# A change to a kernel

A Trainium2 kernel in Tile. Each change is traced through the code before it is run; then its result is given, and at the end why.

## The inputs

From the reference program:

~~~python
D_MODEL = 1024
BATCH = 1
SEQ = 512
DEPTH = 2
GRID_W = 64
CTX_LEN = 256
N_MIXERS = 2
GLA_HEADS = 4
GLA_DK = D_MODEL // 2
GLA_DV = D_MODEL
GLA_DK_HEAD = GLA_DK // GLA_HEADS
GLA_DV_HEAD = GLA_DV // GLA_HEADS
GLA_LOW_RANK = 16
GLA_GATE_NORM = 16.0
GLA_CHUNK = 64
ROPE_BASE = 10000.0
NA_HEADS = 16
NA_HEAD_DIM = D_MODEL // NA_HEADS
NA_KH = 8
NA_KW = 16
D_FF = 2816
CONV_W = 3
EPS = 1e-6
BLOCK = 128
MLA_HEADS = 8
MLA_NOPE = 64
MLA_ROPE = 32
MLA_V = 64
MLA_Q_RANK = 384
MLA_KV_RANK = 256
SB_HEADS = 8
SB_DIM = 64
RET_HEADS = 8
RET_DK = 64
RET_DV = 64
BRANCH_WIDTH = 512
N_BRANCH = 3
D_FF_2 = 4 * D_MODEL
IN_SIZES = (MLA_Q_RANK, MLA_KV_RANK, MLA_ROPE,
            SB_HEADS * SB_DIM, SB_HEADS * SB_DIM, SB_HEADS * SB_DIM,
            RET_HEADS * RET_DK, RET_HEADS * RET_DK, RET_HEADS * RET_DV, RET_HEADS * RET_DV,
            N_BRANCH * D_MODEL)
D_IN = sum(IN_SIZES)
_drawn_inputs = setup_inputs
def setup_inputs(seed=0):
    out = dict(first_inputs(seed))
    for name, value in second_inputs(seed + 1).items():
        if name != "x":
            out[name + "_2"] = value
    return out
def setup_inputs(seed=0):
    import zlib
    import numpy as np
    out = dict(_drawn_inputs(seed))
    spreads = {}
    factors = {'norm1_g': 4.853,
     'norm2_g': 4.669,
     'ffn_conv_b': 7.171,
     'gla_a_b': 4.37,
     'gla_norm_g': 8.0,
     'na_rpb': 8.0,
     'norm_mix_g_2': 2.799,
     'mla_q_norm_g_2': 8.0,
     'mla_kv_norm_g_2': 8.0,
     'ret_norm_g_2': 6.805,
     'final_norm_g_2': 8.12,
     'norm_mlp_g_2': 5.118}
    for name, (base, spread) in spreads.items():
        noise = np.random.default_rng([zlib.crc32(name.encode()), seed]).standard_normal(out[name].shape)
        drawn = base * np.exp(spread * noise) if base else spread * noise
        out[name] = __import__('jax').numpy.asarray(drawn.astype(out[name].dtype))
    for name, factor in factors.items():
        out[name] = (out[name] * factor).astype(out[name].dtype)
    return out
~~~

## The kernel

This version passes the check below. Parts that the changes do not touch are left out, as marked.

~~~python
from contextlib import ExitStack
import numpy as np
import concourse.bass as bass
import concourse.tile as tile
from concourse import mybir
F32 = mybir.dt.float32
F32R = mybir.dt.float32r
U32 = mybir.dt.uint32
I32 = mybir.dt.int32
AF = mybir.ActivationFunctionType
ALU = mybir.AluOpType
AX = mybir.AxisListType
PSUM = bass.MemoryType.PSUM
P = 128
NL = 512
NC = 256
NT = NL + NC
KD = 8
EPS = 1e-6
NEG = -1.0e30
VEC = {}
CON = {}
def _vec_layout():
    off = 0
    for name, n in (
        ("norm1_g", 16), ("norm2_g", 16), ("final_g", 8),
        ("conv_w", 2 * 3 * 22), ("conv_b", 2 * 22), ("gla_norm_g", 2),
        ("norm_mix_g", 16), ("mla_q_norm_g", 6), ("mla_kv_norm_g", 4),
# ... lines 29 to 34 left out
def _con_layout():
    off = 0
    for name, n in (
        ("ident", P), ("ones", P), ("invr", 1), ("invm", 1), ("sgr", 1), ("sgm", 1), ("pio2", 1),
# ... lines 39 to 42 left out
        off += n
    return off
NCON = _con_layout()
# ... lines 46 to 51 stand in the diff
    row, col = i[:, None], i[None, :]
    c = np.zeros((P, NCON), np.float32)
    def put(name, a):
        o, n = CON[name]
        c[:, o:o + n] = a
    put("ident", np.eye(P))
# ... lines 58 to 80 left out
    pos = np.where((i < 64)[:, None], (t // 64)[None, :], (t % 64)[None, :]).astype(np.float32)
# ... lines 82 to 84 left out
    r, cq = i // 16, i % 16
# ... lines 86 to 115 left out
def _lay_out(inp):
# ... lines 117 to 150 left out
    a2 = np.zeros((64, 512), np.float32)
# ... lines 152 to 156 left out
    for l in range(2):
        out[f"ffn_in{l}"] = _wt(g["ffn_w_in"][l], 8, P)
        wo = g["ffn_w_out"][l]
        c0 = 0
# ... lines 161 to 170 left out
    for l in range(2):
        w = g["w_in_2"][l]
        pe = w[:, 640:672]
        sw = np.concatenate([pe[:, 16:], pe[:, :16]], 1)
# ... lines 175 to 188 left out
class Net:
    def __init__(self, tc, io):
        self.tc, self.nc, self.io = tc, tc.nc, io
        self.tap = lambda name, ap: None
    def sb(self, pool, shape, tag, bufs=1, dt=F32):
        return pool.tile(list(shape), dt, tag=tag, bufs=bufs, name=tag)
    def s2(self):
        return self.ps.tile([P, 1024], F32, tag="s2", bufs=2, name="s2")
    def mm(self):
        return self.ps.tile([P, 512], F32, tag="mm", bufs=self.nmm, name="mm")
    def con(self, name):
        o, n = CON[name]
        if o >= NCON0:
            b, t = self.cst2
            return t[:, o - b:o - b + n]
        return self.cst[:, o:o + n]
# ... lines 205 to 210 left out
        o, _ = VEC[name]
        return self.vecs[:, o + j:o + j + n]
    def weight(self, src, n):
        nc = self.nc
        st = self.W.tile([P, 1024], F32, tag="wst", bufs=2, name="wst")
        nc.sync.dma_start(out=st[:, :n], in_=src)
        hi = self.W.tile([P, 1024], F32R, tag="whi", bufs=3, name="whi")
        lo = self.W.tile([P, 1024], F32R, tag="wlo", bufs=3, name="wlo")
        nc.scalar.activation(out=hi[:, :n], in_=st[:, :n], func=AF.Copy)
        nc.vector.tensor_tensor(out=lo[:, :n], in0=st[:, :n], in1=hi[:, :n].bitcast(F32), op=ALU.subtract)
        return hi, lo
    def split(self, hi, lo, src):
        self.nc.scalar.activation(out=hi, in_=src, func=AF.Copy)
        self.nc.vector.tensor_tensor(out=lo, in0=src, in1=hi.bitcast(F32), op=ALU.subtract)
    def mm3(self, outs, whi, wlo, xs, first, last):
        nc = self.nc
        for o, (xh, xl) in zip(outs, xs):
            nc.tensor.matmul(o, whi, xh, start=first, stop=False)
        for o, (xh, xl) in zip(outs, xs):
            nc.tensor.matmul(o, whi, xl, start=False, stop=False)
        for o, (xh, xl) in zip(outs, xs):
            nc.tensor.matmul(o, wlo, xh, start=False, stop=last)
    def setup(self, ctx):
        tc, nc, io = self.tc, self.nc, self.io
        ent = ctx.enter_context
        self.C = ent(tc.tile_pool(name="const", bufs=1))
        self.W = ent(tc.tile_pool(name="wts", bufs=1))
# ... lines 238 to 241 left out
    def rstd(self, out, acc, n, feats):
        nc = self.nc
        ps = self.mm() if n <= 512 else self.s2()
        for o in range(0, n, 512):
            e = min(n, o + 512)
            nc.tensor.matmul(ps[:, o:e], self.con("ones"), acc[:, o:e], start=True, stop=True)
        nc.scalar.activation(out=out[:, :n], in_=ps[:, :n], func=AF.Ln, scale=1.0 / feats, bias=self.eps)
        nc.scalar.activation(out=out[:, :n], in_=out[:, :n], func=AF.Exp, scale=-0.5)
    def ada(self, sg):
        nc, io = self.nc, self.io
        ps = self.mm()
        for kc in range(KD):
            for half in range(2):
                st = self.W.tile([P, 1024], F32, tag="wst", bufs=2, name="wst")
# ... lines 256 to 260 left out
        t = self.W.tile([P, 1024], F32, tag="wst", bufs=2, name="wst")
# ... lines 262 to 275 left out
        acc = self.sb(pool, [P, NT], *tags["acc"])
# ... lines 277 to 280 left out
                sq = self.sb(pool, [P, NT], *tags["sq"])
# ... lines 282 to 284 left out
    def modulate(self, pool, x, gs, sh, shoff, hh, hl, parts, tags, perm=False):
        nc = self.nc
        lo, hi = min(p[0] for p in parts), max(p[1] for p in parts)
        acc = self.sumsq(pool, x, KD, lo, hi, tags)
        rs = self.sb(pool, [P, NT], *tags["rs"])
        self.rstd(rs[:, lo:hi], acc[:, lo:hi], hi - lo, 1024)
        for j in range(KD):
            t = self.sb(pool, [P, NT], *tags["sq"])
# ... lines 293 to 308 left out
        nc, io = self.nc, self.io
# ... lines 310 to 320 left out
    def gla(self, x, hh, hl, y, pool):
        nc, io = self.nc, self.io
# ... lines 323 to 327 left out
        a2 = pool.tile([64, 512], F32, name="a2")
# ... lines 329 to 332 left out
        whi, wlo = self.weight(io["gla_a1"][0, 0], 512)
# ... lines 334 to 341 left out
        def proj(piece):
            whi, wlo = self.weight(io["gla_qkr"][piece, 0], 1024)
            pl, pc = self.mm(), self.mm()
            for k in range(KD):
                self.mm3([pl, pc[:, :NC]], whi[:, P * k:P * k + P], wlo[:, P * k:P * k + P], xs[k], k == 0, k == KD - 1)
            return pl, pc
        def chunks(t):
            return t.rearrange("p (n c) -> p n c", c=P)
        for h in range(4):
            qk = self.sb(pool, [P, 2, NT], "qk", 2)
# ... lines 352 to 390 left out
            for ln, hw in enumerate(LEVELS):
                nb = NT // (2 * hw)
                E = self.sb(pool, [P, 2, NT], "E", 3)
# ... lines 394 to 433 left out
            F = []
# ... lines 435 to 449 left out
                    nc.tensor.transpose(tp[:, n * P:n * P + P], f[:, 1, n * P:n * P + P], self.con("ident"))
# ... lines 451 to 496 left out
        nc, io = self.nc, self.io
        gate = self.mod[sg]
# ... lines 499 to 515 left out
    def ffn(self, l, x, hh, hl, sg, pool, parts):
        nc, io = self.nc, self.io
        lo, hi = min(p[0] for p in parts), max(p[1] for p in parts)
        mod = self.mod[sg]
        def proj(piece):
            outs = [self.mm() for _ in parts]
            whi, wlo = self.weight(io[f"ffn_in{l}"][piece, 0], 1024)
            for k in range(KD):
                self.mm3([o[:, :b - a] for o, (a, b, r) in zip(outs, parts)], whi[:, P * k:P * k + P],
                         wlo[:, P * k:P * k + P], [(hh[:, k, a:b], hl[:, k, a:b]) for a, b, r in parts],
                         k == 0, k == KD - 1)
            return outs
        c0 = 0
        for s, cnt in enumerate(SEGS):
            hid = []
            for n in range(c0, c0 + cnt):
                cv = self.sb(pool, [P, NT], "cv", 2)
                w0, w1, w2 = (self.vec("conv_w", 66 * l + 22 * i + n) for i in range(3))
                for o, (a, b, r) in zip(proj(n), parts):
                    nc.scalar.activation(out=cv[:, a:b], in_=o[:, :b - a], func=AF.Identity, scale=w1,
                                         bias=self.vec("conv_b", 22 * l + n))
# ... lines 537 to 549 left out
    def na(self, x, hh, hl, yh, yl, pool):
        nc, io = self.nc, self.io
# ... lines 552 to 557 left out
        for p in range(8):
# ... lines 559 to 573 left out
            if p % 2 == 0:
                v = self.sb(pool, [P, 6, 256], "v", 2)
                w2 = [self.weight(io["na_v"][p // 2, i], 1024) for i in range(2)]
                for n2 in range(3):
                    pv = self.mm()
                    for m in range(2):
                        n = 2 * n2 + m
                        for j in range(KD):
# ... lines 582 to 584 left out
                            xh, xl = hh[:, j, n * P:n * P + P], hl[:, j, n * P:n * P + P]
# ... lines 586 to 591 left out
            for e in range(2):
                h = 2 * p + e
                raw = self.sb(pool, [P, 8, 48], "rpb", 2)
                src = io["na_rpb"]
# ... lines 596 to 605 left out
                R = slice(64 * e, 64 * e + 64)
                for b in range(4):
# ... lines 608 to 613 left out
                    S = self.sb(pool, [P, 384], "S", 2)
                    m = self.sb(pool, [P, 4], "m", 4)
                    nc.vector.tensor_tensor_reduce(out=S[:, :w], in0=s[:, :w],
                                                   in1=bm[:, BO[b]:BO[b] + cnt].rearrange("p d i j -> p (d i j)"),
                                                   op0=ALU.add, op1=ALU.max, scale=1.0, scalar=-3.0e38,
                                                   accum_out=m[:, 0:1])
# ... lines 620 to 622 left out
                    pt = self.sb(pool, [P, 640], "P", 2)
                    nc.scalar.activation(out=pt[:, :w], in_=S[:, :w], func=AF.Exp, bias=m[:, 0:1], accum_out=m[:, 2:3])
                    nc.scalar.activation(out=pt[:, w:w + NC], in_=s[:, 512:768], func=AF.Exp, bias=m[:, 0:1],
                                         accum_out=m[:, 3:4])
                    nc.vector.tensor_tensor(out=m[:, 2:3], in0=m[:, 2:3], in1=m[:, 3:4], op=ALU.add)
                    nc.vector.reciprocal(out=m[:, 2:3], in_=m[:, 2:3])
                    nc.vector.tensor_scalar(out=pt[:, :w + NC], in0=pt[:, :w + NC], scalar1=m[:, 2:3], scalar2=None,
                                            op0=ALU.mult)
                    tp = self.s2()
                    for c in range(cnt + 2):
                        nc.tensor.transpose(tp[:, c * P:c * P + P], pt[:, c * P:c * P + P], self.con("ident"))
                    T = self.sb(pool, [P, 640], "T", 2)
                    if b % 2:
                        nc.scalar.activation(out=T[:, :w + NC], in_=tp[:, :w + NC], func=AF.Copy)
                    else:
                        nc.vector.tensor_copy(T[:, :w + NC], tp[:, :w + NC])
                    toks = [2 + c for c in range(k0, k1)] + [0, 1]
                    for i, n in enumerate(toks):
                        nc.tensor.matmul(po[R, b * P:b * P + P], v[:, n, P * (p % 2) + 64 * e:P * (p % 2) + 64 * e + 64],
                                         T[:, i * P:i * P + P], start=(i == 0), stop=(i == len(toks) - 1))
# ... lines 643 to 651 stand in the diff
        c2 = float(np.float32(round((2 * np.pi - c1) * 2 ** 19) / 2 ** 19))
# ... lines 653 to 660 stand in the diff
            nc.vector.tensor_scalar(out=n, in0=n, scalar1=magic, scalar2=None, op0=ALU.subtract)
            for c in (c1, c2, c3):
                nc.vector.scalar_tensor_tensor(out=a, in0=n, scalar=-c, in1=a, op0=ALU.mult, op1=ALU.add)
# ... lines 664 to 667 left out
            nc.scalar.activation(out=cs, in_=n, func=AF.Sin, scale=-1.0, bias=self.con("pio2"))
            nc.scalar.activation(out=sn, in_=a, func=AF.Sin)
            nc.vector.tensor_scalar(out=sn, in0=sn, scalar1=self.con("sg" + name), scalar2=None, op0=ALU.mult)
# ... lines 671 to 673 left out
        self.qt = keep.tile([P, NL], F32, name="qt")
        nc.vector.memset(self.qt[0:64], 1.0)
        nc.vector.tensor_copy(self.qt[64:96], cm[64:96])
        nc.vector.tensor_copy(self.qt[96:128], sm[96:128])
        self.kt = cm
# ... lines 679 to 685 stand in the diff
        nc.vector.tensor_copy(self.rc[:, 4, :], self.con("ident"))
# ... lines 687 to 693 stand in the diff
            nc.vector.scalar_tensor_tensor(out=xl[:, j, :], in0=x[:, j, :], scalar=g, in1=xh[:, j, :].bitcast(F32),
                                           op0=ALU.mult, op1=ALU.subtract)
# ... lines 696 to 702 stand in the diff
    def rstd_tok(self, out, acc, feats):
        nc = self.nc
        ps = self.mm()
        for n in range(4):
            nc.tensor.matmul(ps[:, n:n + 1], acc[:, n * P:n * P + P], self.con("ones")[:, 0:1], start=True, stop=True)
        nc.scalar.activation(out=out, in_=ps[:, 0:4], func=AF.Ln, scale=1.0 / feats, bias=self.eps)
        nc.scalar.activation(out=out, in_=out, func=AF.Exp, scale=-0.5)
    def fproj(self, src, xs, kc, col0=0, stride=P, m=P, w=None):
        nc = self.nc
        whi, wlo = w or self.weight(src, kc * stride)
        o = self.mm()
        for k in range(kc):
# ... lines 715 to 736 stand in the diff
                    pv = self.mm()
                    for m in range(2):
                        n = 2 * n2 + m
                        o = pv[:, 256 * m:256 * m + 256]
                        for k in range(KD):
                            wh, wl = w2[k // 4]
                            ws = slice(256 * (k % 4), 256 * (k % 4) + 256)
                            a, b = xh[:, k, n * P:n * P + P], xl[:, k, n * P:n * P + P]
                            nc.tensor.matmul(o, a, wh[:, ws], start=(k == 0), stop=False)
                            nc.tensor.matmul(o, a, wl[:, ws], start=False, stop=False)
# ... lines 747 to 797 stand in the diff
            for k in range(2):
                a, b = ckv[k][0][:, n * P:n * P + P], ckv[k][1][:, n * P:n * P + P]
                nc.tensor.matmul(o, a, wv[0][:, k * 512:k * 512 + 512], start=(k == 0), stop=False)
                nc.tensor.matmul(o, a, wv[1][:, k * 512:k * 512 + 512], start=False, stop=False)
                nc.tensor.matmul(o, b, wv[0][:, k * 512:k * 512 + 512], start=False, stop=(k == 1))
# ... lines 803 to 939 stand in the diff
                vh = rv[half][:, n, :].rearrange("p (h e) -> p h e", e=64)
                mu = self.sb(pool, [P, 4, 1], "mu", 2)
# ... lines 942 to 1007 stand in the diff
        rsb = self.sb(pool, [P, NL], "rsb", 1)
        self.rstd(rsb, acc, NL, 1024)
        xs = [(xh[:, k, :], xl[:, k, :]) for k in range(KD)]
        for s in range(4):
# ... lines 1012 to 1018 stand in the diff
                nc.gpsimd.tensor_tensor(out=t, in0=t, in1=t, op=ALU.mult)
                self.split(yh, yl, t)
                hid.append((yh, yl))
            for n in range(KD):
                o = self.fproj(io[f"w_dn{l}"][n, s], hid, KD)
                nc.vector.tensor_tensor(out=x[:, n, :], in0=x[:, n, :], in1=o, op=ALU.add)
class _Shift:
    def __init__(self, ap, off):
        self.ap, self.off = ap, off
    def __getitem__(self, key):
        return self.ap[key[0], slice(key[1].start - self.off, key[1].stop - self.off)]
def emit(tc, io):
    nc = tc.nc
    net = Net(tc, io)
    with ExitStack() as top:
        net.setup(top)
        LATP, CTXP = (NC, NT, 0), (0, NC, 1)
        with ExitStack() as b1:
            pool = lambda n: tc.tile_pool(name=n, bufs=1)
            net.nmm = 4
            net.ps = b1.enter_context(tc.tile_pool(name="psum1", bufs=1, space=PSUM))
            H = b1.enter_context(pool("H"))
            hh = H.tile([P, KD, NT], F32R, name="hh")
            hl = H.tile([P, KD, NT], F32R, name="hl")
            with ExitStack() as g:
                XY = g.enter_context(pool("XY"))
                with ExitStack() as gg:
                    G = gg.enter_context(tc.tile_pool(name="G", bufs=1))
# ... lines 1047 to 1058 left out
            with ExitStack() as f:
# ... lines 1060 to 1065 left out
                with pool("F0") as F:
                    gs = net.gains(2, 0, "norm2_g", 0)
                    net.modulate(F, x, gs, net.mod[1], 8, hh, hl, [CTXP, LATP],
                                 dict(acc=("acc", 1), rs=("rs", 1), sq=("cv", 2), hu=("hu", 2)))
                    net.ffn(0, x, hh, hl, 2, F, [LATP, CTXP])
                with pool("N") as N:
# ... lines 1072 to 1074 left out
                    net.modulate(N, x, gs, net.mod[3], 8, hh, hl, [CTXP, LATP],
                                 dict(acc=("k", 2), rs=("v", 2), sq=("T", 2), hu=("P", 2)), perm=True)
# ... lines 1077 to 1079 left out
                X = top.enter_context(tc.tile_pool(name="x2", bufs=1, side="right"))
                x2 = X.tile([P, KD, NL], F32, name="x2")
                with pool("F1") as F:
                    gs = net.gains(5, 0, "norm2_g", 1)
                    net.modulate(F, x, gs, net.mod[4], 8, hh, hl, [LATP],
                                 dict(acc=("acc", 1), rs=("rs", 1), sq=("cv", 2), hu=("hu", 2)))
                    net.ffn(1, x, hh, hl, 5, F, [LATP])
                    acc = net.sumsq(F, x, KD, NC, NT, dict(acc=("acc", 1), sq=("cv", 2)))
                    rs = net.sb(F, [P, NT], "rs", 1)
                    net.rstd(rs[:, NC:NT], acc[:, NC:NT], NL, 1024)
                    for j in range(KD):
# ... lines 1091 to 1108 stand in the diff
            G = b2.enter_context(tc.tile_pool(name="fin", bufs=1))
            acc = net.sb(G, [P, NL], "acc", 1)
            for j in range(KD):
# ... lines 1112 to 1124 stand in the diff
def kernel(**inputs):
    import concourse.bacc as bacc
    from concourse.bass_utils import run_bass_kernel_spmd
    nc = bacc.Bacc("TRN2", target_bir_lowering=False, num_devices=1)
    arrays = _lay_out(inputs)
    io = {}
    for name, a in arrays.items():
        io[name] = nc.dram_tensor(name, a.shape, mybir.dt.from_np(a.dtype), kind="ExternalInput").ap()
    io["out"] = nc.dram_tensor("out", (P, KD, NL), F32, kind="ExternalOutput").ap()
# ... lines 1134 to 1138 left out
~~~

## The check

Each version is built for the chip and then run in the instruction-level simulator with its race detector on. The run must end, and the outputs must be finite and agree with the reference within bounds. A version can fail by a data race, a semaphore race, a deadlock, NaN or inf, wrong values, a read of memory that it has not written, or a refusal by the build. The simulator fills memory that was never written with NaN and refuses most reads of bytes that still belong to an earlier tile. Tile gives a tile its slot at its first write; tiles of one tag take their slots in the order in which the code first writes them, while other ready work may be reordered; a deadlock over slots is found when the kernel is built.

## Change 1, to the kernel above

~~~diff
--- before.py
+++ after.py
@@ -46,6 +46,7 @@
 NCON0 = CON["uf"][0]
 SEGS = (8, 7, 7)
 T2 = 16
+TA = 13
 LEVELS = (64, 32, 16, 8, 4, 2, 1)
 def _constants():
     i = np.arange(P)
@@ -643,9 +644,9 @@
             self.split(yh[:, p, :], yl[:, p, :], po)
     def tables(self, keep, pool):
         nc, io = self.nc, self.io
-        pos = self.sb(pool, [P, NL], "t2", T2, I32)
+        pos = self.sb(pool, [P, NL], "ta", TA, I32)
         nc.scalar.dma_start(out=pos, in_=io["pos"].to_broadcast([P, NL]))
-        pf = self.sb(pool, [P, NL], "t2", T2)
+        pf = self.sb(pool, [P, NL], "ta", TA)
         nc.vector.tensor_copy(pf, pos)
         magic = 12582912.0
         c1 = 6.28125
@@ -653,8 +654,8 @@
         c3 = float(np.float32(2 * np.pi - c1 - c2))
         out = []
         for name in ("r", "m"):
-            a = self.sb(pool, [P, NL], "t2", T2)
-            n = self.sb(pool, [P, NL], "t2", T2)
+            a = self.sb(pool, [P, NL], "ta", TA)
+            n = self.sb(pool, [P, NL], "ta", TA)
             nc.vector.tensor_scalar(out=a, in0=pf, scalar1=self.con("inv" + name), scalar2=None, op0=ALU.mult)
             nc.vector.tensor_scalar(out=n, in0=a, scalar1=float(np.float32(1 / (2 * np.pi))), scalar2=magic,
                                     op0=ALU.mult, op1=ALU.add)
@@ -679,7 +680,7 @@
         nc.vector.tensor_copy(self.kt[0:64], sm[0:64])
         self.load_con(keep, "mask_sb", "blk64")
         o = CON["tri_sb"][0]
-        st = self.sb(pool, [P, NL], "t2", T2)
+        st = self.sb(pool, [P, NL], "ta", TA)
         nc.scalar.dma_start(out=st, in_=io["con"][:, o:o + 4 * P])
         self.rc = keep.tile([P, 5, P], F32R, name="rc")
         nc.vector.tensor_copy(self.rc[:, 0:4, :], st.rearrange("p (n q) -> p n q", q=P))
@@ -687,7 +688,7 @@
         self.tri_sb_r, self.neg_sb_r, self.neg_mla_r, self.nones_r, self.ident_r = (self.rc[:, i, :] for i in range(5))
     def norm2(self, pool, x, gname, l, xh, xl):
         nc = self.nc
-        acc = self.sb(pool, [P, NL], "acc", 1)
+        acc = self.sb(pool, [P, NL], "ta", TA)
         for j in range(KD):
             g = self.vec(gname, 8 * l + j)
             nc.scalar.activation(out=xh[:, j, :], in_=x[:, j, :], func=AF.Copy, scale=g)
@@ -696,7 +697,7 @@
             if j == 0:
                 nc.scalar.activation(out=acc, in_=x[:, j, :], func=AF.Square)
             else:
-                sq = self.sb(pool, [P, NL], "t2", T2)
+                sq = self.sb(pool, [P, NL], "ta", TA)
                 nc.scalar.activation(out=sq, in_=x[:, j, :], func=AF.Square)
                 nc.gpsimd.tensor_tensor(out=acc, in0=acc, in1=sq, op=ALU.add)
         return acc
@@ -715,22 +716,29 @@
             c = slice(k * stride + col0, k * stride + col0 + m)
             self.mm3([o[:m]], whi[:, c], wlo[:, c], [xs[k]], k == 0, k == kc - 1)
         return o
-    def mix(self, l, x, xh, xl, pool):
+    def mix(self, l, x, xd, xh, xl, pool):
         nc, io = self.nc, self.io
-        def t2(dt=F32):
-            return self.sb(pool, [P, NL], "t2", T2, dt)
         acc = self.norm2(pool, x, "norm_mix_g", l, xh, xl)
         rsb = self.sb(pool, [P, NL], "rsb", 1)
         self.rstd(rsb, acc, NL, 1024)
         rst = self.sb(pool, [P, 4], "rst", 1)
         self.rstd_tok(rst, acc, 1024)
+        for j in range(KD):
+            nc.gpsimd.dma_start(out=xd[:, j, :], in_=x[:, j, :])
+        tag = lambda name, n, dt=F32: self.sb(pool, [P, NL], name, n, dt)
+        tf = lambda dt=F32: tag("tf", 4, dt)
+        ta = lambda dt=F32: tag("ta", TA, dt)
+        th = lambda: tag("th", 8, F32R)
+        ty = lambda: tag("ty", 10, F32R)
+        ma = lambda: self.ps.tile([P, NL], F32, tag="ma", bufs=4, name="ma")
+        yps = lambda: self.ps.tile([P, NL], F32, tag="yp", bufs=1, name="yp")
         xs = [(xh[:, k, :], xl[:, k, :]) for k in range(KD)]
         def proj(piece):
             return self.fproj(io[f"w_in{l}"][piece, 0], xs, KD)
         def vproj(i):
             vs = []
             for half in range(2):
-                v = self.sb(pool, [P, 4, 256], "v", 3)
+                v = self.sb(pool, [P, 4, 256], "v", 4)
                 vs.append(v)
                 w2 = [self.weight(io[f"w_v{l}"][2 * i + half, j], 1024) for j in range(2)]
                 for n2 in range(2):
@@ -747,51 +755,60 @@
                             nc.tensor.matmul(o, b, wh[:, ws], start=False, stop=(k == KD - 1))
                         nc.scalar.activation(out=v[:, n, :], in_=o, func=AF.Copy, scale=rst[:, n:n + 1])
             return vs
-        cqh, cql = [], []
-        stats = []
-        for lo, hi, gname, feats in ((0, 3, "mla_q_norm_g", 384), (3, 5, "mla_kv_norm_g", 256)):
-            a2 = self.sb(pool, [P, NL], "t2", T2)
+        def scaled(out, ps, sc=None):
+            if sc is None:
+                nc.vector.tensor_tensor(out=out, in0=ps, in1=rsb, op=ALU.mult)
+            else:
+                nc.vector.scalar_tensor_tensor(out=out, in0=ps, scalar=sc, in1=rsb, op0=ALU.mult, op1=ALU.mult)
+            return out
+        def sbqk(p):
+            return [scaled(tag("s6", 6), proj(piece), sc) for piece, sc in ((6 + p, 0.125), (10 + p, None))]
+        cq, stats = [], []
+        for lo, hi, gname in ((0, 3, "mla_q_norm_g"), (3, 5, "mla_kv_norm_g")):
+            a2 = ta()
             for j in range(lo, hi):
-                c = t2()
-                nc.vector.tensor_tensor(out=c, in0=proj(j), in1=rsb, op=ALU.mult)
+                c = scaled(ta(), proj(j))
                 g = self.vec(gname, (hi - lo) * l + j - lo)
-                h1 = self.sb(pool, [P, NL], "g2", 16, F32R)
-                l1 = self.sb(pool, [P, NL], "g2", 16, F32R)
+                h1, l1 = ty(), ty()
                 nc.scalar.activation(out=h1, in_=c, func=AF.Copy, scale=g)
                 nc.vector.scalar_tensor_tensor(out=l1, in0=c, scalar=g, in1=h1.bitcast(F32), op0=ALU.mult,
                                                op1=ALU.subtract)
-                cqh.append(h1)
-                cql.append(l1)
+                cq.append((h1, l1))
                 if j == lo:
                     nc.scalar.activation(out=a2, in_=c, func=AF.Square)
                 else:
-                    s = t2()
+                    s = ta()
                     nc.scalar.activation(out=s, in_=c, func=AF.Square)
                     nc.gpsimd.tensor_tensor(out=a2, in0=a2, in1=s, op=ALU.add)
             stats.append(a2)
-        rq = self.sb(pool, [P, NL], "rr", 2)
-        self.rstd(rq, stats[0], NL, 384)
-        nc.vector.scalar_tensor_tensor(out=rq, in0=self.qt, scalar=96.0 ** -0.5, in1=rq, op0=ALU.mult, op1=ALU.mult)
-        rkv = self.sb(pool, [P, NL], "rr", 2)
-        self.rstd(rkv, stats[1], NL, 256)
-        rkt = self.sb(pool, [P, 4], "rkt", 1)
-        self.rstd_tok(rkt, stats[1], 256)
-        cq = list(zip(cqh[:3], cql[:3]))
-        ckv = list(zip(cqh[3:], cql[3:]))
+        cq, ckv = cq[:3], cq[3:]
         pk = proj(5)
-        tk = t2()
+        tk = tf()
         nc.vector.tensor_tensor(out=tk, in0=self.kt, in1=rsb, op=ALU.mult)
-        t1 = t2()
+        t1 = tf()
         nc.vector.tensor_tensor(out=t1[64:128], in0=pk[0:64], in1=tk[0:64], op=ALU.mult)
         nc.vector.tensor_tensor(out=tk[64:128], in0=pk[64:128], in1=tk[64:128], op=ALU.mult)
         nc.vector.tensor_tensor(out=t1[64:128], in0=t1[64:128], in1=tk[64:128], op=ALU.add)
         kk = []
         for i in range(2):
-            kh = self.sb(pool, [P, NL], "g2", 16, F32R)
-            kl = self.sb(pool, [P, NL], "g2", 16, F32R)
+            kh, kl = th(), th()
             self.split(kh[64:128], kl[64:128], t1[64:128])
             kk.append((kh, kl))
-        vm = [self.sb(pool, [P, 4, 256], "v", 3) for _ in range(2)]
+        rkv = ta()
+        self.rstd(rkv, stats[1], NL, 256)
+        rkt = self.sb(pool, [P, 4], "rkt", 1)
+        self.rstd_tok(rkt, stats[1], 256)
+        rq = ta()
+        self.rstd(rq, stats[0], NL, 384)
+        nc.vector.scalar_tensor_tensor(out=rq, in0=self.qt, scalar=96.0 ** -0.5, in1=rq, op0=ALU.mult, op1=ALU.mult)
+        sb = [sbqk(0)]
+        wk = self.weight(io[f"w_uk{l}"][0, 0], 1024)
+        kraw = []
+        for p in range(4):
+            t = tag("k4", 4)
+            nc.vector.tensor_tensor(out=t, in0=self.fproj(None, ckv, 2, P * p, 512, P, wk), in1=rkv, op=ALU.mult)
+            kraw.append(t)
+        vm = [self.sb(pool, [P, 4, 256], "v", 4) for _ in range(2)]
         wv = self.weight(io[f"w_uv{l}"][0, 0], 1024)
         for n in range(4):
             o = self.mm()
@@ -803,137 +820,143 @@
             for half in range(2):
                 nc.scalar.activation(out=vm[half][:, n, :], in_=o[:, 256 * half:256 * half + 256], func=AF.Copy,
                                      scale=rkt[:, n:n + 1])
-        def ytiles():
-            return (self.sb(pool, [P, NL], "y", self.ny, F32R), self.sb(pool, [P, NL], "y", self.ny, F32R))
+        qraw = []
+        for p in range(4):
+            wq = self.weight(io[f"w_uq{l}"][p, 0], 768)
+            for e in range(2):
+                q = x[:, 2 * p + e, :]
+                nc.vector.tensor_tensor(out=q, in0=self.fproj(None, cq, 3, P * e, 256, P, wq), in1=rq, op=ALU.mult)
+                qraw.append(q)
         def av(yp, e, v, h, a, sb):
             c = 64 * (h % 4)
             nc.tensor.matmul(yp[64 * e:64 * e + 64, sb * P:], v[h // 4][:, sb, c:c + 64], a, start=(sb == 0),
                              stop=True, skip_group_check=True)
-        merged = []
-        def branch(n, c, ys, wb):
-            g = t2()
-            nc.vector.tensor_tensor(out=g, in0=proj(26 + 8 * n + c), in1=rsb, op=ALU.mult)
-            nc.scalar.activation(out=g, in_=g, func=AF.Tanh, scale=0.5)
-            u = self.fproj(None, ys, 4, P * (c % 2), 256, P, wb)
-            if n == 0:
-                merged.append(self.sb(pool, [P, NL], "g2", 16))
-                nc.vector.scalar_tensor_tensor(out=merged[c], in0=g, scalar=1.0, in1=u, op0=ALU.add, op1=ALU.mult)
-            else:
-                nc.vector.scalar_tensor_tensor(out=g, in0=g, scalar=1.0, in1=u, op0=ALU.add, op1=ALU.mult)
-                nc.gpsimd.tensor_tensor(out=merged[c], in0=merged[c], in1=g, op=ALU.add)
-        def branches(n, ys):
+        def gate(piece, t):
+            scaled(t, proj(piece))
+            nc.scalar.activation(out=t, in_=t, func=AF.Tanh, scale=0.5)
+            return t
+        def up(n, ys):
             for c in range(KD):
                 if c % 2 == 0:
                     wb = self.weight(io[f"w_br{l}"][4 * n + c // 2, 0], 1024)
-                branch(n, c, ys, wb)
-        ya, yb, yc = [], [], []
-        wk = self.weight(io[f"w_uk{l}"][0, 0], 1024)
-        for p in range(4):
-            wq = self.weight(io[f"w_uq{l}"][p, 0], 768)
-            yp = self.mm()
-            for e in range(2):
-                h = 2 * p + e
-                q = t2()
-                nc.vector.tensor_tensor(out=q, in0=self.fproj(None, cq, 3, P * e, 256, P, wq), in1=rq, op=ALU.mult)
-                qh, ql = t2(F32R), t2(F32R)
-                self.split(qh, ql, q)
+                yield c, self.fproj(None, ys, 4, P * (c % 2), 256, P, wb)
+        def pairs(mk):
+            return [(lambda a, b: (self.split(a, b, t), (a, b))[1])(th(), th()) for t in mk]
+        def out_pair(src):
+            y = (ty(), ty())
+            self.split(y[0], y[1], src)
+            return y
+        ya = []
+        blocks = [(h, b) for h in range(8) for b in range(4)]
+        live = {}
+        def mla_scores(h, b):
+            e = h % 2
+            if b == 0:
+                qh, ql = th(), th()
+                nc.scalar.activation(out=qh, in_=qraw[h], func=AF.Copy)
+                nc.gpsimd.tensor_tensor(out=ql, in0=qraw[h], in1=qh.bitcast(F32), op=ALU.subtract)
                 kh, kl = kk[e]
-                kn = t2()
-                nc.vector.tensor_tensor(out=kn[:64], in0=self.fproj(None, ckv, 2, 64 * h, 512, 64, wk)[:64],
-                                        in1=rkv[:64], op=ALU.mult)
-                self.split(kh[:64], kl[:64], kn[:64])
-                pT = [t2() for _ in range(4)]
-                for b in range(4):
-                    w = (b + 1) * P
-                    s = self.mm()
-                    B = slice(b * P, b * P + P)
-                    nc.tensor.matmul(s[:, :w], qh[:, B], kh[:, :w], start=True, stop=False)
-                    nc.tensor.matmul(s[:, :w], qh[:, B], kl[:, :w], start=False, stop=False)
-                    nc.tensor.matmul(s[:, :w], ql[:, B], kh[:, :w], start=False, stop=True)
-                    nc.tensor.matmul(s[:, B], self.ident_r, self.neg_mla_r, start=False, stop=True, skip_group_check=True)
-                    m = self.sb(pool, [P, 2], "m", 4)
-                    nc.vector.tensor_reduce(out=m[:, 0:1], in_=s[:, :w], op=ALU.max, axis=AX.X)
-                    nc.vector.tensor_scalar(out=m[:, 0:1], in0=m[:, 0:1], scalar1=-1.0, scalar2=None, op0=ALU.mult)
-                    pt = t2()
-                    nc.scalar.activation(out=pt[:, :w], in_=s[:, :w], func=AF.Exp, bias=m[:, 0:1], accum_out=m[:, 1:2])
-                    nc.vector.reciprocal(out=m[:, 1:2], in_=m[:, 1:2])
-                    nc.vector.tensor_scalar(out=pt[:, :w], in0=pt[:, :w], scalar1=m[:, 1:2], scalar2=None, op0=ALU.mult)
-                    tp = self.mm()
-                    for c in range(b + 1):
-                        nc.tensor.transpose(tp[:, c * P:c * P + P], pt[:, c * P:c * P + P], self.con("ident"))
-                    for c in range(b + 1):
-                        nc.scalar.activation(out=pT[c][:, B], in_=tp[:, c * P:c * P + P], func=AF.Copy)
-                for b in range(4):
-                    av(yp, e, vm, h, pT[b][:, b * P:], b)
-            y = ytiles()
-            self.split(y[0], y[1], yp)
-            ya.append(y)
+                self.split(kh[:64], kl[:64], kraw[h // 2][64 * e:64 * e + 64])
+                live["q"] = (qh, ql)
+            (qh, ql), (kh, kl) = live["q"], kk[e]
+            w = (b + 1) * P
+            s = ma()
+            B = slice(b * P, b * P + P)
+            nc.tensor.matmul(s[:, :w], qh[:, B], kh[:, :w], start=True, stop=False)
+            nc.tensor.matmul(s[:, :w], qh[:, B], kl[:, :w], start=False, stop=False)
+            nc.tensor.matmul(s[:, :w], ql[:, B], kh[:, :w], start=False, stop=True)
+            nc.tensor.matmul(s[:, B], self.ident_r, self.neg_mla_r, start=False, stop=True, skip_group_check=True)
+            m = self.sb(pool, [P, 2], "m", 6)
+            nc.vector.tensor_reduce(out=m[:, 0:1], in_=s[:, :w], op=ALU.max, axis=AX.X)
+            nc.vector.tensor_scalar(out=m[:, 0:1], in0=m[:, 0:1], scalar1=-1.0, scalar2=None, op0=ALU.mult)
+            pt = ta()
+            nc.scalar.activation(out=pt[:, :w], in_=s[:, :w], func=AF.Exp, bias=m[:, 0:1], accum_out=m[:, 1:2])
+            nc.vector.reciprocal(out=m[:, 1:2], in_=m[:, 1:2])
+            nc.vector.tensor_scalar(out=pt[:, :w], in0=pt[:, :w], scalar1=m[:, 1:2], scalar2=None, op0=ALU.mult)
+            live[h, b] = pt
+        def mla_av(h, b):
+            e = h % 2
+            if e == 0 and b == 0:
+                live["yp"] = yps()
+            yp, pt = live["yp"], live.pop((h, b))
+            w = (b + 1) * P
+            tp = ma()
+            for c in range(b + 1):
+                nc.tensor.transpose(tp[:, c * P:c * P + P], pt[:, c * P:c * P + P], self.con("ident"))
+            T = ta()
+            nc.scalar.activation(out=T[:, :w], in_=tp[:, :w], func=AF.Copy)
+            c0 = 64 * (h % 4)
+            for c in range(b + 1):
+                nc.tensor.matmul(yp[64 * e:64 * e + 64, b * P:b * P + P], vm[h // 4][:, c, c0:c0 + 64],
+                                 T[:, c * P:c * P + P], start=(c == 0), stop=(c == b), skip_group_check=True)
+            if e == 1 and b == 3:
+                ya.append(out_pair(yp))
+        LAG = 2
+        for i in range(len(blocks) + LAG):
+            if i < len(blocks):
+                mla_scores(*blocks[i])
+            if i >= LAG:
+                mla_av(*blocks[i - LAG])
         for i in range(4):
             self.tap(f"ya{i}", ya[i][0].bitcast(F32))
-        branches(0, ya)
+        sb += [sbqk(p) for p in (1, 2)]
         sv = vproj(0)
-        rq8 = self.sb(pool, [P, NL], "rr", 2)
-        nc.vector.tensor_scalar(out=rq8, in0=rsb, scalar1=0.125, scalar2=None, op0=ALU.mult)
+        merged = [gate(26 + c, x[:, c, :]) for c in range(KD)]
+        yb = []
         for p in range(4):
-            qk = []
-            for piece, sc in ((6 + p, rq8), (10 + p, rsb)):
-                t = t2()
-                nc.vector.tensor_tensor(out=t, in0=proj(piece), in1=sc, op=ALU.mult)
-                a, b = self.sb(pool, [P, NL], "g2", 16, F32R), self.sb(pool, [P, NL], "g2", 16, F32R)
-                self.split(a, b, t)
-                qk.append((a, b))
-            (qh, ql), (kh, kl) = qk
-            yp = self.mm()
+            if p == 1:
+                sb.append(sbqk(3))
+            (qh, ql), (kh, kl) = pairs(sb[p])
+            yp = yps()
             for e in range(2):
                 h = 2 * p + e
                 R = slice(64 * e, 64 * e + 64)
                 zs, sps = {}, {}
-                for blocks in ((2, 3), (1,), (0,)):
-                    zt = self.mm()
+                for blk in ((2, 3), (1,), (0,)):
+                    zt = ma()
                     pos = 0
-                    for sb in blocks:
-                        w = NL - sb * P
+                    for s in blk:
+                        w = NL - s * P
                         z = zt[:, pos:pos + w]
-                        S = slice(sb * P, sb * P + P)
-                        nc.tensor.matmul(z, kh[R, S], qh[R, sb * P:], start=(pos == 0), stop=False, skip_group_check=True)
-                        nc.tensor.matmul(z, kh[R, S], ql[R, sb * P:], start=False, stop=False, skip_group_check=True)
-                        nc.tensor.matmul(z, kl[R, S], qh[R, sb * P:], start=False, stop=True, skip_group_check=True)
-                        zs[sb] = (z, pos)
+                        S = slice(s * P, s * P + P)
+                        nc.tensor.matmul(z, kh[R, S], qh[R, s * P:], start=(pos == 0), stop=False, skip_group_check=True)
+                        nc.tensor.matmul(z, kh[R, S], ql[R, s * P:], start=False, stop=False, skip_group_check=True)
+                        nc.tensor.matmul(z, kl[R, S], qh[R, s * P:], start=False, stop=True, skip_group_check=True)
+                        zs[s] = (z, pos)
                         pos += w
-                    l1 = t2()
+                    l1 = ta()
                     nc.scalar.activation(out=l1[:, :pos], in_=zt[:, :pos], func=AF.Abs)
                     nc.scalar.activation(out=l1[:, :pos], in_=l1[:, :pos], func=AF.Exp, scale=-1.0)
                     nc.scalar.activation(out=l1[:, :pos], in_=l1[:, :pos], func=AF.Ln, bias=1.0)
                     nc.vector.scalar_tensor_tensor(out=l1[:, :pos], in0=zt[:, :pos], scalar=0.0, in1=l1[:, :pos],
                                                    op0=ALU.max, op1=ALU.add)
-                    sh, sl = t2(F32R), t2(F32R)
-                    for sb in blocks:
-                        o = zs[sb][1]
+                    sh, sl = ta(F32R), ta(F32R)
+                    for s in blk:
+                        o = zs[s][1]
                         nc.gpsimd.tensor_tensor(out=l1[:, o:o + P], in0=l1[:, o:o + P], in1=self.con("mask_sb"),
                                                 op=ALU.mult)
-                        sps[sb] = (sh[:, o:o + NL - sb * P], sl[:, o:o + NL - sb * P])
+                        sps[s] = (sh[:, o:o + NL - s * P], sl[:, o:o + NL - s * P])
                     self.split(sh[:, :pos], sl[:, :pos], l1[:, :pos])
-                    for sb in reversed(blocks):
-                        z = zs[sb][0]
-                        for s2 in range(sb, 4):
-                            wt = self.tri_sb_r if s2 == sb else self.nones_r
+                    for s in reversed(blk):
+                        z = zs[s][0]
+                        for s2 in range(s, 4):
+                            wt = self.tri_sb_r if s2 == s else self.nones_r
                             for part in sps[s2]:
-                                nc.tensor.matmul(z[:, (s2 - sb) * P:], wt, part, start=False, stop=True,
+                                nc.tensor.matmul(z[:, (s2 - s) * P:], wt, part, start=False, stop=True,
                                                  skip_group_check=True)
                         nc.tensor.matmul(z[:, :P], self.ident_r, self.neg_sb_r, start=False, stop=True,
                                          skip_group_check=True)
                     nc.scalar.activation(out=l1[:, :pos], in_=zt[:, :pos], func=AF.Exp)
-                    for sb in blocks:
-                        o = zs[sb][1]
-                        zs[sb] = (l1[:, o:o + NL - sb * P],)
-                for sb in range(4):
-                    av(yp, e, sv, h, zs[sb][0], sb)
-            y = ytiles()
-            self.split(y[0], y[1], yp)
-            yb.append(y)
+                    for s in blk:
+                        o = zs[s][1]
+                        zs[s] = (l1[:, o:o + NL - s * P],)
+                for s in range(4):
+                    av(yp, e, sv, h, zs[s][0], s)
+            yb.append(out_pair(yp))
         for i in range(4):
             self.tap(f"yb{i}", yb[i][0].bitcast(F32))
-        branches(1, yb)
+        for c, u in up(0, ya):
+            nc.vector.scalar_tensor_tensor(out=merged[c], in0=merged[c], scalar=1.0, in1=u, op0=ALU.add, op1=ALU.mult)
         rv = vproj(1)
         for n in range(4):
             for half in range(2):
@@ -942,66 +965,75 @@
                 nc.vector.tensor_reduce(out=mu[:, :, 0], in_=vh, op=ALU.add, axis=AX.X)
                 nc.vector.tensor_scalar(out=mu, in0=mu, scalar1=1.0 / 64, scalar2=None, op0=ALU.mult)
                 nc.vector.tensor_tensor(out=vh, in0=vh, in1=mu.to_broadcast([P, 4, 64]), op=ALU.subtract)
+        rt, rg = [], []
         for p in range(4):
             qk = []
             for i in range(2):
-                raw, sw = t2(), t2()
-                nc.vector.tensor_tensor(out=raw, in0=proj(14 + 4 * i + p), in1=rsb, op=ALU.mult)
+                raw, sw = tag("s6", 6), tf()
+                scaled(raw, proj(14 + 4 * i + p))
                 for b in range(4):
                     nc.scalar.dma_start(out=sw[32 * b:32 * b + 32], in_=raw[32 * (b ^ 1):32 * (b ^ 1) + 32])
                 nc.gpsimd.tensor_tensor(out=sw, in0=sw, in1=self.sinr, op=ALU.mult)
                 nc.vector.tensor_tensor(out=raw, in0=raw, in1=self.cosr, op=ALU.mult)
                 nc.vector.tensor_tensor(out=raw, in0=raw, in1=sw, op=ALU.add)
-                a, b = self.sb(pool, [P, NL], "g2", 16, F32R), self.sb(pool, [P, NL], "g2", 16, F32R)
-                self.split(a, b, raw)
-                qk.append((a, b))
-            (qh, ql), (kh, kl) = qk
-            yp = self.mm()
+                qk.append(raw)
+            rt.append(qk)
+            rg.append(scaled(tag("k4", 4), proj(22 + p)))
+        yc = []
+        for p in range(4):
+            (qh, ql), (kh, kl) = pairs(rt[p])
+            yp = yps()
             for e in range(2):
                 h = 2 * p + e
                 R = slice(64 * e, 64 * e + 64)
-                D = t2()
+                D = ta()
                 nc.scalar.dma_start(out=D, in_=io["decay"][:, h * NL:h * NL + NL])
-                for sb in range(4):
-                    w = NL - sb * P
-                    S = slice(sb * P, sb * P + P)
-                    z = self.mm()[:, :w]
-                    nc.tensor.matmul(z, kh[R, S], qh[R, sb * P:], start=True, stop=False)
-                    nc.tensor.matmul(z, kh[R, S], ql[R, sb * P:], start=False, stop=False)
-                    nc.tensor.matmul(z, kl[R, S], qh[R, sb * P:], start=False, stop=True)
-                    a = t2()
+                for s in range(4):
+                    w = NL - s * P
+                    S = slice(s * P, s * P + P)
+                    z = ma()[:, :w]
+                    nc.tensor.matmul(z, kh[R, S], qh[R, s * P:], start=True, stop=False)
+                    nc.tensor.matmul(z, kh[R, S], ql[R, s * P:], start=False, stop=False)
+                    nc.tensor.matmul(z, kl[R, S], qh[R, s * P:], start=False, stop=True)
+                    a = ta()
                     nc.vector.tensor_tensor(out=a[:, :w], in0=z, in1=D[:, :w], op=ALU.mult)
-                    av(yp, e, rv, h, a[:, :w], sb)
-            sq = t2()
+                    av(yp, e, rv, h, a[:, :w], s)
+            sq = ta()
             nc.scalar.activation(out=sq, in_=yp, func=AF.Square)
-            vp = self.mm()
+            vp = ma()
             nc.tensor.matmul(vp, self.con("blk64"), sq, start=True, stop=True)
-            rs = t2()
+            rs = ta()
             nc.scalar.activation(out=rs, in_=vp, func=AF.Ln, bias=self.eps)
             nc.scalar.activation(out=rs, in_=rs, func=AF.Exp, scale=-0.5)
             nc.vector.tensor_tensor(out=rs, in0=yp, in1=rs, op=ALU.mult)
-            g = t2()
-            nc.vector.tensor_tensor(out=g, in0=proj(22 + p), in1=rsb, op=ALU.mult)
+            g = rg[p]
             nc.scalar.activation(out=g, in_=g, func=AF.Silu)
             nc.vector.scalar_tensor_tensor(out=rs, in0=rs, scalar=self.vec("ret_norm_g", 4 * l + p), in1=g, op0=ALU.mult,
                                            op1=ALU.mult)
-            y = ytiles()
-            self.split(y[0], y[1], rs)
-            yc.append(y)
+            yc.append(out_pair(rs))
         for i in range(4):
             self.tap(f"yc{i}", yc[i][0].bitcast(F32))
-        branches(2, yc)
+        def merge(c, g, u):
+            nc.vector.scalar_tensor_tensor(out=g, in0=g, scalar=1.0, in1=u, op0=ALU.add, op1=ALU.mult)
+            nc.gpsimd.tensor_tensor(out=merged[c], in0=merged[c], in1=g, op=ALU.add)
+        for n, ys in ((1, yb), (2, yc)):
+            us = up(n, ys)
+            for c in range(KD):
+                g = gate(26 + 8 * n + c, tf())
+                merge(c, g, next(us)[1])
+        ms = []
         for c in range(KD):
             self.tap(f"merged{c}", merged[c])
-        mh, ml = xh, xl
-        for c in range(KD):
-            nc.scalar.activation(out=mh[:, c, :], in_=merged[c], func=AF.Copy, scale=0.5)
-            nc.vector.scalar_tensor_tensor(out=ml[:, c, :], in0=merged[c], scalar=0.5, in1=mh[:, c, :].bitcast(F32),
-                                           op0=ALU.mult, op1=ALU.subtract)
-        ms = [(mh[:, k, :], ml[:, k, :]) for k in range(KD)]
+            mh, ml = ta(F32R), th()
+            nc.scalar.activation(out=mh, in_=merged[c], func=AF.Copy, scale=0.5)
+            nc.vector.scalar_tensor_tensor(out=ml, in0=merged[c], scalar=0.5, in1=mh.bitcast(F32), op0=ALU.mult,
+                                           op1=ALU.subtract)
+            ms.append((mh, ml))
         for n in range(KD):
+            r = ta()
+            nc.scalar.dma_start(out=r, in_=xd[:, n, :])
             o = self.fproj(io[f"w_out{l}"][n, 0], ms, KD)
-            nc.vector.tensor_tensor(out=x[:, n, :], in0=x[:, n, :], in1=o, op=ALU.add)
+            nc.vector.tensor_tensor(out=x[:, n, :], in0=r, in1=o, op=ALU.add)
     def mlp(self, l, x, xh, xl, pool):
         nc, io = self.nc, self.io
         acc = self.norm2(pool, x, "norm_mlp_g", l, xh, xl)
@@ -1012,7 +1044,7 @@
             hid = []
             for n in range(8):
                 o = self.fproj(io[f"w_up{l}"][8 * s + n, 0], xs, KD)
-                t = self.sb(pool, [P, NL], "t2", T2)
+                t = self.sb(pool, [P, NL], "ta", TA)
                 nc.vector.scalar_tensor_tensor(out=t, in0=o, scalar=0.0, in1=rsb, op0=ALU.max, op1=ALU.mult)
                 yh = self.sb(pool, [P, NL], "y", self.ny, F32R)
                 yl = self.sb(pool, [P, NL], "y", self.ny, F32R)
@@ -1091,18 +1123,19 @@
                         nc.vector.scalar_tensor_tensor(out=x2[:, j, :], in0=x[:, j, NC:NT], scalar=net.vec("final_g", j),
                                                        in1=rs[:, NC:NT], op0=ALU.mult, op1=ALU.mult)
         with ExitStack() as b2:
-            net.nmm = 8
+            net.nmm = 3
             net.ps = b2.enter_context(tc.tile_pool(name="psum2", bufs=1, space=PSUM))
             H = b2.enter_context(tc.tile_pool(name="H2", bufs=1))
             xh = H.tile([P, KD, NL], F32R, name="xh")
             xl = H.tile([P, KD, NL], F32R, name="xl")
             TB = b2.enter_context(tc.tile_pool(name="TB", bufs=1))
+            DR = b2.enter_context(tc.tile_pool(name="spill", bufs=1, space=bass.MemoryType.DRAM))
+            xd = DR.tile([P, KD, NL], F32, name="xd")
             for l in range(2):
                 with tc.tile_pool(name=f"mix{l}", bufs=1) as G:
                     if l == 0:
                         net.tables(TB, G)
-                    net.ny = 12
-                    net.mix(l, x2, xh, xl, G)
+                    net.mix(l, x2, xd, xh, xl, G)
                 with tc.tile_pool(name=f"mlp{l}", bufs=1) as G:
                     net.ny = 20
                     net.mlp(l, x2, xh, xl, G)
@@ -1112,13 +1145,13 @@
                 if j == 0:
                     nc.scalar.activation(out=acc, in_=x2[:, j, :], func=AF.Square)
                 else:
-                    sq = net.sb(G, [P, NL], "t2", T2)
+                    sq = net.sb(G, [P, NL], "ta", TA)
                     nc.scalar.activation(out=sq, in_=x2[:, j, :], func=AF.Square)
                     nc.vector.tensor_tensor(out=acc, in0=acc, in1=sq, op=ALU.add)
             rs = net.sb(G, [P, NL], "rsb", 1)
             net.rstd(rs, acc, NL, 1024)
             for j in range(KD):
-                o = net.sb(G, [P, NL], "t2", T2)
+                o = net.sb(G, [P, NL], "ta", TA)
                 nc.vector.scalar_tensor_tensor(out=o, in0=x2[:, j, :], scalar=net.vec("final_norm_g", j), in1=rs,
                                                op0=ALU.mult, op1=ALU.mult)
                 nc.sync.dma_start(out=io["out"][:, j, :], in_=o)
~~~

### Trace

1. The diff, in order.
 - `TA = 13` added. `tables`, `norm2`, `mlp` and the final norm move from tag `t2` (16) to `ta` (13); `norm2`'s `acc` joins `ta`.
 - `mix` takes `xd` (DRAM) and copies `x` out to it. New tags: `tf` 4, `ta` 13, `th` 8, `ty` 10, `s6` 6, `k4` 4; `v` goes from 3 to 4. PSUM: `mm` 3, `ma` 4, `yp` 1.
 - MLA: raw q goes into `x[:, 2p+e, :]`, raw k into four `k4` tiles of 128 rows. Scores run two blocks ahead of `mla_av`.
 - `merged` lives in `x`; branch products `up(0)` and `up(1)` come after the attention that produces the next branch.
 - Retention q/k sit in `s6`, its gate in `k4`. The end reloads `xd` and writes `x`.
 - `emit`: `nmm` 8 to 3, a DRAM pool, `ny = 12` removed.

2. PSUM space. `ma` is [128, 512] F32, one 2 KiB bank; 3 + 4 + 1 = 8 banks. `s2` is not reached, because `rstd` takes `self.mm()` for n = 512. This fits exactly.

3. SBUF space of the mix pool at 2 KiB per [P, 512] slot. Before: t2 32, acc 2, g2 32, rr 4, v 12, y 24, rsb 2 = 108 KiB. After: ta 26, tf 8, th 16, ty 20, s6 12, k4 8, v 16, rsb 2 = 108 KiB. The `m` tag gains two small slots. The pool barely grows; the kernel-wide total cannot be formed.

4. Does the spill order hold? `nc.gpsimd.dma_start(out=xd[:, j, :], in_=x[:, j, :])` reads x before `q = x[:, 2 * p + e, :]` is written. Tile tracks WAR on x and RAW on `xd`, and both are tiles. For l = 1 the second write of `xd` follows the l = 0 reads `in_=xd[:, n, :]`. The spill's DMAs stand on the Pool and ACT queues, between which only completion semaphores order them, and Tile generates those.

5. x as storage. Head h's q is in slice h; `merged[c]` then overwrites slice c by `scaled(t, proj(piece))`, after `qraw[c]` has been read twice in `mla_scores`. The last `x[:, n, :]` write needs `o`, which needs all eight `ms` pairs, hence all reads of `merged`. The values survive as needed.

6. `ty`, 10 slots. The five cq pairs take 10. `ya` takes 8 once `cq` and `ckv` are dead (all their reads stand before the MLA loop). `yb[0]` takes the last 2. Does `yb[1]` deadlock, since `ya` is freed only by `up(0, ya)` further down? `up(0)` needs `mm`, weight slots and `merged`. The tiles ahead of it in those tags since the MLA loop are `sbqk(1)`, `sbqk(2)`, `sbqk(3)` (p == 1), `vproj(0)` and the gates, none of which needs a `ty` slot. `sbqk(3)` needs two `s6` slots, freed by `pairs(sb[0])`. So `up(0)` is ready work and may go first. The same holds for `yc[1]` and `up(1, yb)`, which needs `mm`, `tf` and weights only.

7. `s6`, 6 slots, with eight `raw` tiles in the retention loop. The seventh and eighth (p = 3) need `rt[0]` freed by `pairs(rt[0])`, printed later. That call needs four `th` slots and no `mm`, so three stalled `mm` banks do not block it. It frees exactly two slots, which is enough.

8. `th`, 8 slots: `kk` holds 4, each head's q pair 2, so two heads fit. Later 4 per pair of heads, two deep; at the end `ml` takes all 8. `ta`: stick-breaking holds 3 `l1` + 6 `sh`/`sl` = 9 of 13 per head. The end holds 8 `mh` + 5 `r` = 13, and each `r` is freed by its own add. `k4`: 4 `kraw`, then 4 `rg` after MLA. `v`: vm 2 + sv 2, then rv takes vm's slots. No cycle appears.

9. MLA numerics. First trip (0, 0): w = 128, one transpose, one product with start and stop. A middle block (3, 1): w = 256, products c = 0 (start), c = 1 (stop) into columns 128:256. Last (7, 3): w = 512, four products into 384:512. Each start clears bits of bank × the e half's quadrants, and the other blocks' groups are already closed. A cleared bit leaves finished data alone. `out_pair(yp)` follows (h odd, b = 3). These are right.

10. Operand legality of the k split. Head rows come from `self.split(kh[:64], kl[:64], kraw[h // 2][64 * e:64 * e + 64])`. Inside `split`, the VectorE line is `tensor_tensor(out=lo, in0=src, in1=hi.bitcast(F32), op=ALU.subtract)`.
 - h = 0, e = 0: in0 = kraw[0][0:64], in1 = kh[0:64]. Both start at partition 0.
 - h = 1, e = 1: in0 = kraw[0][64:128], start partition 64; in1 = kh[0:64], start partition 0. Both are SBUF.
 - h = 7: again 64 against 0.
Is a pair of different starts allowed? The Trainium skill's VectorE page says that the compiler back end compares the start partitions of the SBUF inputs of `tensor_tensor` and refuses the instruction with NCC_IBIR297 when they differ. Tile's waits for such instructions cover the hang hazard, which is a separate matter from that refusal.

11. Did the old code have this form? It wrote `kn[:64]` from a 64-column projection and split `kn[:64]` into `kh[:64]`: starts 0 and 0. The rope line `t1[64:128]` = `pk[0:64]` × `tk[0:64]` shifts only the output, with one PSUM input. The split of `t1[64:128]` into `kh[64:128]` is 64 and 64. So the mismatch is new, and nothing printed evades it.

12. Other operands. The GpSimd `ql` subtraction reads x and `qh`, both from partition 0 in SBUF. `scaled` has one PSUM input and SBUF `rsb`. The ACT half of the k split has one tensor input, so its 64-to-0 move pairs nothing. These raise nothing further.

13. Weighing. Slot order, dependences and values hold as printed; the tight points are `ty` and `s6`, which rest on reordering. The unequal start partitions occur for the four odd heads in each layer on every schedule, and they are met at the build. Forecast: the build refuses the kernel over the VectorE subtract with SBUF inputs at partitions 64 and 0. The remaining doubt is whether this build applies that back-end check, since Tile itself accommodates the form.

Verdict before the run: the build refuses it (chance of passing: 27 in 100).

### Result

The version passed the check.

## Why change 1 passed

A near version deadlocked:

~~~text
DeadlockException: Deadlock detected!
Tile ma_16437 (needed by I-16438, InstMatmult from kernel.py::919) is waiting for a slot of tag 'ma' (without tag= or offset=, a tile's tag is its name) of pool 'psum2' (bufs=4); all of that tag's slots are held by ma_16319, ma_16347, ma_16374, ma_16396.
Tile ta_16329 (needed by I-16332, InstTensorTensor from kernel.py::224) is waiting for a slot of tag 'ta' (without tag= or offset=, a tile's tag is its name) of pool 'mix0' (bufs=8); all of that tag's slots are held by ta_16277, ta_16282, ta_16283, ta_16301, ta_16306, ta_16307, ta_16323, ta_16328.
[cut]
~~~

From that version to this one (the hunks that bear on the fault; 10 others are left out):

~~~diff
--- before.py
+++ after.py
@@ -47,4 +47,5 @@
 SEGS = (8, 7, 7)
 T2 = 16
+TA = 13
 LEVELS = (64, 32, 16, 8, 4, 2, 1)
 def _constants():
@@ -727,5 +728,5 @@
         tag = lambda name, n, dt=F32: self.sb(pool, [P, NL], name, n, dt)
         tf = lambda dt=F32: tag("tf", 4, dt)
-        ta = lambda dt=F32: tag("ta", 8, dt)
+        ta = lambda dt=F32: tag("ta", TA, dt)
         th = lambda: tag("th", 8, F32R)
         ty = lambda: tag("ty", 10, F32R)
@@ -762,5 +763,5 @@
             return out
         def sbqk(p):
-            return [scaled(tag("s8", 8), proj(piece), sc) for piece, sc in ((6 + p, 0.125), (10 + p, None))]
+            return [scaled(tag("s6", 6), proj(piece), sc) for piece, sc in ((6 + p, 0.125), (10 + p, None))]
         cq, stats = [], []
         for lo, hi, gname in ((0, 3, "mla_q_norm_g"), (3, 5, "mla_kv_norm_g")):
@@ -899,9 +900,11 @@
         for i in range(4):
             self.tap(f"ya{i}", ya[i][0].bitcast(F32))
-        sb += [sbqk(p) for p in (1, 2, 3)]
+        sb += [sbqk(p) for p in (1, 2)]
         sv = vproj(0)
         merged = [gate(26 + c, x[:, c, :]) for c in range(KD)]
         yb = []
         for p in range(4):
+            if p == 1:
+                sb.append(sbqk(3))
             (qh, ql), (kh, kl) = pairs(sb[p])
             yp = yps()
~~~

The place that matters for the near version's deadlock is the stick-breaking loop. For each head, each of the three groups in `((2, 3), (1,), (0,))` writes `l1 = ta()` and `sh, sl = ta(F32R), ta(F32R)`. The last group's products read every earlier `sps[s2]`. The `av` calls run from `s = 0`, which needs that last group, so the earlier `l1` tiles stay live as well. Nine `ta` tiles are therefore live before any is freed.

`TA = 13`, used in `ta = lambda dt=F32: tag("ta", TA, dt)`, gives nine slots and four spare. The near version had `tag("ta", 8, dt)`. Its message lists eight holders: 16277, 16282, 16283; 16301, 16306, 16307; 16323, 16328. This fits `l1, sh, sl` twice, then `l1, sh`. The waiting `ta_16329` is then likely the third `sl`, written by the `InstTensorTensor` that is likely `split`'s subtract. The full `ma` tag is likely a consequence: its holders fit the third group's `zt` and the next head's three.

The rule comes from the message and code: a tag needs as many slots as tiles live before the first release. The five more `ta` slots cost 10 KiB per partition. `s8` (8) becoming `s6` (6) gives back 4 KiB of it; where the other 6 KiB come from is not in the printed hunks. In the stick-breaking loop the six `s6` slots suffice because `sbqk(3)` waits only for `pairs(sb[0])`; in the retention loop the last two `raw` tiles wait for `pairs(rt[0])`, as step 7 says.

On a chip. No chip run of this version is shown, and a pass in the simulator leaves that open.

The trace in hindsight. Step 13 went wrong, with the last clause of step 11, "nothing printed evades it", where that means a refusal. Steps 10 and 11 read the operands correctly: `kraw[h // 2][64 * e:64 * e + 64]` starts at 64 for odd heads and `kh[:64]` at 0. But the refusal NCC_IBIR297, which a skill page ascribes to the compiler back end, was assumed to be part of this build. The version was built and passed, so the build used by the check did not refuse the form; whether the compiler back end would refuse it is not shown. The description of Tile that it makes later VectorE instructions wait behind such a one showed the form to be accepted there, and step 13 named that doubt but weighed it too low. The passing version does contain the form.

Step 8 counted the decisive "9 of 13" correctly but gave it half a line, without saying why the earlier `l1` tiles stay live. The byte sums of step 3 (108 KiB both ways) and the `ty` and `s6` counts of steps 6 and 7 recount correctly.

To carry over. When a tag's slot count is cut or tags are merged, count the tiles live before the first release in the deepest loop, here three groups of three for one head, and compare with the slots. Before forecasting a refusal by a named back-end check, ask whether the build in use runs that check.
